# A change to a kernel

A Trainium2 kernel in Tile. Each change is traced through the code before it is run; then its result is given, and at the end why.

## The inputs

From the reference program:

~~~python
D_MODEL = 2048
BATCH = 1
SEQ = 512
DEPTH = 1
H_A = 8
DQK_A = 128
DV_A = 256
D_A = H_A * DV_A
QK_A = H_A * DQK_A
CHUNK = 64
CONV_K = 4
H_B = 16
D_NOPE = 128
D_ROPE = 64
D_HQK = D_NOPE + D_ROPE
D_VB = 128
D_B = H_B * D_VB
Q_LORA = 512
KV_LORA = 512
Q_BLOCK = 128
ROPE_THETA = 10000.0
EPS = 1e-6
NEG_INF = -1e30
SPLIT_SIZES = (QK_A, QK_A, D_A, D_A, H_A, H_A, D_A, Q_LORA, KV_LORA, D_ROPE, D_B, D_MODEL, D_MODEL)
N_IN = sum(SPLIT_SIZES)
kernel_name = "hybrid_mlstm_mla_gated_block"
_drawn_inputs = setup_inputs
def setup_inputs(seed: int = 0) -> dict:
    key = jax.random.key(seed)
    ks = jax.random.split(key, 16)
    f32 = jnp.float32
    def nrm(k, shape, scale):
        return jax.random.normal(k, shape, f32) * scale
    x = nrm(ks[0], (BATCH, SEQ, D_MODEL), 1.0)
    positions = (jax.random.randint(ks[1], (BATCH, 1), 0, 1024, dtype=jnp.int32)
                 + jnp.arange(SEQ, dtype=jnp.int32)[None, :])
    norm_g = 1.0 + nrm(ks[2], (DEPTH, D_MODEL), 0.02)
    w_in = nrm(ks[3], (DEPTH, D_MODEL, N_IN), D_MODEL ** -0.5)
    kb1, kb2 = jax.random.split(ks[4])
    gate_bias = jnp.concatenate([nrm(kb1, (DEPTH, H_A), 0.1),
                                 jnp.linspace(3.0, 6.0, H_A, dtype=f32)[None, :] + nrm(kb2, (DEPTH, H_A), 0.1)], axis=-1)
    conv_w = nrm(ks[5], (DEPTH, CONV_K, 2 * QK_A), CONV_K ** -0.5)
    mlstm_norm_g = 1.0 + nrm(ks[6], (DEPTH, D_A), 0.02)
    w_a = nrm(ks[7], (DEPTH, D_A, D_MODEL), D_A ** -0.5)
    q_lat_g = 1.0 + nrm(ks[8], (DEPTH, Q_LORA), 0.02)
    kv_lat_g = 1.0 + nrm(ks[9], (DEPTH, KV_LORA), 0.02)
    w_uq = nrm(ks[10], (DEPTH, Q_LORA, H_B * D_HQK), Q_LORA ** -0.5)
    w_ukv = nrm(ks[11], (DEPTH, KV_LORA, H_B * (D_NOPE + D_VB)), KV_LORA ** -0.5)
    q_norm_g = 1.0 + nrm(ks[12], (DEPTH, D_HQK), 0.02)
    k_norm_g = 1.0 + nrm(ks[13], (DEPTH, D_HQK), 0.02)
    w_b = nrm(ks[14], (DEPTH, D_B, D_MODEL), D_B ** -0.5)
    w_out = nrm(ks[15], (DEPTH, D_MODEL, D_MODEL), D_MODEL ** -0.5)
    return {"x": x, "positions": positions, "norm_g": norm_g, "w_in": w_in, "gate_bias": gate_bias,
            "conv_w": conv_w, "mlstm_norm_g": mlstm_norm_g, "w_a": w_a, "q_lat_g": q_lat_g,
            "kv_lat_g": kv_lat_g, "w_uq": w_uq, "w_ukv": w_ukv, "q_norm_g": q_norm_g,
            "k_norm_g": k_norm_g, "w_b": w_b, "w_out": w_out}
def setup_inputs(seed=0):
    import zlib
    import numpy as np
    out = dict(_drawn_inputs(seed))
    spreads = {}
    factors = {'norm_g': 7.557,
     'mlstm_norm_g': 8.0,
     'q_lat_g': 8.0,
     'kv_lat_g': 8.0,
     'q_norm_g': 8.0,
     'k_norm_g': 8.0}
    for name, (base, spread) in spreads.items():
        noise = np.random.default_rng([zlib.crc32(name.encode()), seed]).standard_normal(out[name].shape)
        drawn = base * np.exp(spread * noise) if base else spread * noise
        out[name] = __import__('jax').numpy.asarray(drawn.astype(out[name].dtype))
    for name, factor in factors.items():
        out[name] = (out[name] * factor).astype(out[name].dtype)
    return out
~~~

## The kernel

This version passes the check below. Parts that the changes do not touch are left out, as marked.

~~~python
# ... lines 1 to 5 stand in the diff
from concourse import mybir
from concourse._compat import with_exitstack
F32 = mybir.dt.float32
F32R = mybir.dt.float32r
BF16 = mybir.dt.bfloat16
I32 = mybir.dt.int32
AF = mybir.ActivationFunctionType
ALU = mybir.AluOpType
AX = mybir.AxisListType
P = 128
S = 512
T = S // P
D = 2048
KD = D // P
EPS = 1e-6
MASKED = -1e30
H_A, DK_A, DV_A = 8, 128, 256
H_B, DN, DR, DVB = 16, 128, 64, 128
DHQ = DN + DR
LORA = 512
KL = LORA // P
# ... lines 27 to 32 stand in the diff
    tc: tile.TileContext,
    x, positions, norm_g, w_in, gate_bias, conv_w, mlstm_norm_g, w_a,
    q_lat_g, kv_lat_g, w_uq, w_ukv, q_norm_g, k_norm_g, w_b, w_out,
    ident_c, tri_c, mask_c, freq_c,
    out,
    probe=None,
):
    nc = tc.nc
    V, A, G, PE, SP = nc.vector, nc.scalar, nc.gpsimd, nc.tensor, nc.sync
    cst = ctx.enter_context(tc.tile_pool(name="cst", bufs=1))
    hp = ctx.enter_context(tc.tile_pool(name="hp", bufs=1))
    wp = ctx.enter_context(tc.tile_pool(name="wp", bufs=1))
    bp = ctx.enter_context(tc.tile_pool(name="bp", bufs=NB_BIG))
    tp = ctx.enter_context(tc.tile_pool(name="tp", bufs=NB_T))
    sp = ctx.enter_context(tc.tile_pool(name="sp", bufs=4))
    pa = ctx.enter_context(tc.tile_pool(name="pa", bufs=NB_ACC, space=bass.MemoryType.PSUM))
    pb = ctx.enter_context(tc.tile_pool(name="pb", bufs=NB_AUX, space=bass.MemoryType.PSUM))
    dp = ctx.enter_context(tc.tile_pool(name="dp", bufs=1, space=bass.MemoryType.DRAM))
    uid = [0]
    def nm(s):
        uid[0] += 1
        return f"{s}_{uid[0]}"
    def const(shape, dt, name):
        return cst.tile(shape, dt, tag=name, name=name)
    def big(shape, dt, name):
        return bp.tile(shape, dt, tag="big", name=nm(name))
    def tmp(n, name, dt=F32):
        return tp.tile([P, 516], dt, tag="tmp", name=nm(name))[:, :n]
    def small(shape, name, bufs=None):
        return sp.tile(shape, F32, tag=name, name=nm(name), bufs=bufs)
    def acc():
        return pa.tile([P, 512], F32, tag="acc", name=nm("acc"))
    def aux():
        return pb.tile([P, 512], F32, tag="aux", name=nm("aux"))
    def f32(ap):
        return ap.bitcast(F32)
    def split(dst_hi, dst_lo, src):
        A.copy(dst_hi, src)
        V.tensor_tensor(dst_lo, src, f32(dst_hi), ALU.subtract)
    def split_scaled(dst_hi, dst_lo, src, scale):
        A.activation(dst_hi, src, AF.Copy, scale=scale)
        V.scalar_tensor_tensor(dst_lo, src, scale, f32(dst_hi), ALU.mult, ALU.subtract)
    def mm3(ps, lh, ll, rh, rl, start, stop):
        PE.matmul(ps, lh, rh, start=start, stop=False)
        PE.matmul(ps, lh, rl, start=False, stop=False)
        PE.matmul(ps, ll, rh, start=False, stop=stop)
    def rsqrt(dst, a, n):
        y = small([P, n], "rs_y")
        t = small([P, n], "rs_t")
        G.tensor_tensor(y, a, mhalf[:, :n], ALU.pow)
        G.tensor_tensor(t, a, y, ALU.mult)
        G.tensor_tensor(t, t, y, ALU.mult)
        G.tensor_scalar(t, t, -0.5, 1.5, ALU.mult, ALU.add)
        G.tensor_tensor(dst, t, y, ALU.mult)
    def load_w(src, col, width, kn):
        per = max(1, 512 // width)
        hi = lo = None
        for k in range(kn):
            if k % per == 0:
                raw = wp.tile([P, per, width], F32, tag="raw", name=nm("raw"), bufs=NB_RAW)
                SP.dma_start(
                    raw,
                    src[k * P:(k + per) * P, col:col + width].rearrange("(r p) c -> p r c", p=P),
                )
                hi = wp.tile([P, per, width], F32R, tag="whi", name=nm("whi"), bufs=NB_W)
                lo = wp.tile([P, per, width], F32R, tag="wlo", name=nm("wlo"), bufs=NB_L)
                split(hi, lo, raw)
            yield hi[:, k % per, :], lo[:, k % per, :]
    def proj_tok(weights, width, lhs, kn, evac):
        ps = [acc() for _ in range(T)]
        for k, (wh, wl) in enumerate(weights):
            lh, ll = lhs(k)
# ... lines 105 to 112 stand in the diff
            rh, rl = rhs(k)
# ... lines 114 to 121 stand in the diff
    SP.dma_start(ng, norm_g.rearrange("o (k p) -> p (o k)", p=P))
    hT = {}
    ssx = const([P, KD, T], F32, "ssx")
    junk = const([P, 512], BF16, "junk")
    def make_h(k):
        xr = wp.tile([P, T, P], F32, tag="raw", name=nm("xr"), bufs=NB_RAW)
        SP.dma_start(xr, x[0, :, k * P:(k + 1) * P].rearrange("(t p) c -> p t c", p=P))
        ps = aux()
        for t in range(T):
            PE.transpose(ps[:, t * P:(t + 1) * P], xr[:, t, :], ident)
        hi = hp.tile([P, S], F32R, tag=f"hh{k}", name=nm("hh"))
        lo = hp.tile([P, S], F32R, tag=f"hl{k}", name=nm("hl"))
        split_scaled(hi, lo, ps, ng[:, k:k + 1])
        hT[k] = (hi, lo)
        sq = tmp(512, "sq")
        G.tensor_tensor(sq, xr.rearrange("p t c -> p (t c)"), xr.rearrange("p t c -> p (t c)"), ALU.mult)
        V.tensor_reduce(ssx[:, k, :], sq.rearrange("p (t c) -> p t c", t=T), AX.X, ALU.add)
    def get_h(k):
# ... lines 140 to 142 left out
    wg_raw = const([P, KD, 16], F32, "wg_raw")
    cq = [big([P, 2, 512], F32, "cq") for _ in range(2)]
    ckv = [big([P, 2, 512], F32, "ckv") for _ in range(2)]
    misc = const([P, T, 80], F32, "misc")
    def evac_c(g):
        def evac(t, ps):
            q, kv = cq[t // 2][:, t % 2, :], ckv[t // 2][:, t % 2, :]
            if g == 0:
                A.copy(q[:, 0:368], ps)
            elif g == 1:
                A.copy(q[:, 368:512], ps[:, 0:144])
                V.tensor_copy(kv[:, 0:224], ps[:, 144:368])
            else:
                A.copy(kv[:, 224:512], ps[:, 0:288])
                V.tensor_copy(misc[:, t, :], ps[:, 288:368])
        return evac
    def load_c2():
        for k in range(KD):
            raw = wp.tile([P, 352], F32, tag="raw", name=nm("raw"), bufs=NB_RAW)
            SP.dma_start(raw, w_in[k * P:(k + 1) * P, OFF_C + 736:OFF_C + 1088])
            hi = wp.tile([P, 368], F32R, tag="whi", name=nm("whi"), bufs=NB_W)
            lo = wp.tile([P, 368], F32R, tag="wlo", name=nm("wlo"), bufs=NB_L)
# ... lines 165 to 171 stand in the diff
    ones = const([P, P], F32, "ones")
    G.memset(ones, 1.0)
    msx = const([P, T], F32, "msx")
    V.tensor_reduce(msx, ssx.rearrange("p j t -> p t j"), AX.X, ALU.add)
    V.tensor_scalar(msx, msx, 1.0 / D, EPS, ALU.mult, ALU.add)
    r = const([P, T], F32, "r")
    rsqrt(r, msx, T)
    r_half = const([P, T], F32, "r_half")
    V.tensor_scalar(r_half, r, 0.5, None, ALU.mult)
    rB = const([P, S], F32, "rB")
    ps_r = aux()
    for t in range(T):
        dg = tmp(P, "diag")
# ... lines 185 to 191 stand in the diff
    SP.dma_start(mask_f, mask_c)
    maskb = const([P, P], BF16, "maskb")
    V.tensor_copy(maskb, mask_f)
    tri = const([P, P], F32, "tri")
    SP.dma_start(tri, tri_c)
    qlg = const([P, KL], F32, "qlg")
    SP.dma_start(qlg, q_lat_g.rearrange("o (k p) -> p (o k)", p=P))
    kvlg = const([P, KL], F32, "kvlg")
    SP.dma_start(kvlg, kv_lat_g.rearrange("o (k p) -> p (o k)", p=P))
    gqn = const([P, 1], F32, "gqn")
    SP.dma_start(gqn, q_norm_g[:, 0:DN].rearrange("o p -> p o"))
    gkn = const([P, 1], F32, "gkn")
    SP.dma_start(gkn, k_norm_g[:, 0:DN].rearrange("o p -> p o"))
    gqr = const([P, DR], F32, "gqr")
    SP.dma_start(gqr, q_norm_g[0:1, DN:DHQ].broadcast_to([P, DR]))
    gkr = const([P, DR], F32, "gkr")
    SP.dma_start(gkr, k_norm_g[0:1, DN:DHQ].broadcast_to([P, DR]))
    gbias = const([P, 16], F32, "gbias")
    SP.dma_start(gbias, gate_bias[0:1, :].broadcast_to([P, 16]))
    freq = const([P, 32], F32, "freq")
    SP.dma_start(freq, freq_c[0:1, :].broadcast_to([P, 32]))
    pos_i = const([P, T], I32, "pos_i")
    SP.dma_start(pos_i, positions.rearrange("o (t p) -> p (o t)", p=P))
    cw = const([P, KD, 4], F32, "cw")
    for j in range(4):
        SP.dma_start(cw[:, :, j], conv_w[0, j, :].rearrange("(k p) -> p k", p=P))
# ... lines 218 to 224 stand in the diff
    angf, jq, z2, sn = [ropes[0][:, a, :] for a in range(4)]
    cs, j4, qa = [ropes[1][:, a, :] for a in range(3)]
    ang = angf.rearrange("p (t f) -> p t f", t=T)
    for t in range(T):
        V.tensor_scalar(ang[:, t, :], freq, pos_f[:, t:t + 1], None, ALU.mult)
    MAGIC = 12582912.0
    V.tensor_scalar(jq, angf, float(np.float32(2.0 / math.pi)), MAGIC, ALU.mult, ALU.add)
    V.tensor_scalar(jq, jq, -MAGIC, None, ALU.add)
    rest = math.pi / 2
    parts = []
    for _ in range(4):
        m, e = math.frexp(rest)
        part = math.floor(m * 64) / 64 * 2.0 ** e
        parts.append(part)
        rest -= part
    parts.append(rest)
    for part in parts:
        V.scalar_tensor_tensor(angf, jq, -part, angf, ALU.mult, ALU.add)
# ... lines 243 to 246 left out
    for c in SC[1:]:
        V.scalar_tensor_tensor(sn, sn, c, z2, ALU.add, ALU.mult)
    V.scalar_tensor_tensor(sn, sn, 1.0, angf, ALU.bypass, ALU.mult)
    V.tensor_tensor(sn, sn, angf, ALU.add)
    V.tensor_scalar(cs, z2, CC[0], None, ALU.mult)
# ... lines 252 to 255 left out
    V.tensor_scalar(j4, j4, -MAGIC, None, ALU.add)
    V.scalar_tensor_tensor(j4, j4, -4.0, jq, ALU.mult, ALU.add)
    V.tensor_tensor(qa, j4, j4, ALU.mult)
    V.tensor_scalar(qa, qa, -1.0, 1.0, ALU.mult, ALU.add)
# ... lines 260 to 262 left out
    V.tensor_scalar(qb, qb, -1.0, 1.0, ALU.mult, ALU.add)
    V.tensor_tensor(qb, qb, j4, ALU.mult)
    sc_t = tmp(256, "sc_t").rearrange("p (a n) -> p a n", a=2)
# ... lines 266 to 269 left out
    V.tensor_tensor(cosf, cs, qa, ALU.mult)
    V.tensor_tensor(cosf, cosf, z2, ALU.subtract)
    V.tensor_tensor(z2, cs, qb, ALU.mult)
    V.tensor_tensor(sinf, sn, qa, ALU.mult)
    V.tensor_tensor(sinf, sinf, z2, ALU.add)
    def rope_tables(g, tab):
        ta, tb = tab[:, 0], tab[:, 1]
        g1 = g[:, 0:32].unsqueeze(1).broadcast_to([P, T, 32])
        g2 = g[:, 32:64].unsqueeze(1).broadcast_to([P, T, 32])
        G.tensor_tensor(ta[:, :, 0:32], cos_t, g1, ALU.mult)
        G.tensor_tensor(ta[:, :, 32:64], cos_t, g2, ALU.mult)
        V.scalar_tensor_tensor(tb[:, :, 0:32], sin_t, -1.0, g2, ALU.mult, ALU.mult)
        G.tensor_tensor(tb[:, :, 32:64], sin_t, g1, ALU.mult)
# ... lines 283 to 315 stand in the diff
    G.tensor_tensor(krt[:, :, 32:64], kr[:, :, 0:32], rkb[:, :, 32:64], ALU.mult)
# ... lines 317 to 323 stand in the diff
        def evac_q(t, ps):
            pv = ps.rearrange("p (u f) -> p u f", u=2)
            A.copy(qn[:, t], pv[:, :, 0:DN])
# ... lines 327 to 333 stand in the diff
        def evac_kv(t, ps):
            pv = ps.rearrange("p (u w f) -> p u w f", u=2, w=2)
            V.tensor_copy(kn[:, t], pv[:, :, 0, :])
# ... lines 337 to 343 stand in the diff
        rs = small([P, 2, T, 2], "rs")
        rsqrt(rs.rearrange("p a t u -> p (a t u)"), ms.rearrange("p a t u -> p (a t u)"), 16)
        srq = small([P, T, 2], "srq")
        G.tensor_scalar(srq, rs[:, 0], DHQ ** -0.5, None, ALU.mult)
        qro = tmp(512, "qro").rearrange("p (t u f) -> p t u f", t=T, u=2)
        qrt = tmp(512, "qrt").rearrange("p (t u f) -> p t u f", t=T, u=2)
        def ub(tab):
            return tab.unsqueeze(2).broadcast_to([P, T, 2, tab.shape[-1]])
        G.tensor_tensor(qro, qr, ub(rqa), ALU.mult)
        G.tensor_tensor(qrt[:, :, :, 0:32], qr[:, :, :, 32:64], ub(rqb[:, :, 0:32]), ALU.mult)
        G.tensor_tensor(qrt[:, :, :, 32:64], qr[:, :, :, 0:32], ub(rqb[:, :, 32:64]), ALU.mult)
        G.tensor_tensor(qro, qro, qrt, ALU.add)
# ... lines 356 to 372 stand in the diff
            PE.transpose(ps[:, t * P:(t + 1) * P], src(t), ident)
        o = big([P, 2, S], F32R, name)
        if scale is None:
            split(o[:, 0, :], o[:, 1, :], ps)
# ... lines 377 to 441 stand in the diff
    fp, ip = gt[:, :, 8:16], gt[:, :, 0:8]
    e = small([P, T, 8], "lg_e", bufs=1)
    V.scalar_tensor_tensor(e, fp, -1.0, fp, ALU.mult, ALU.max)
    A.activation(e, e, AF.Exp, scale=-1.0)
    zq = small([P, T, 8], "lg_z", bufs=1)
    V.tensor_scalar(zq, e, 2.0, None, ALU.add)
    V.reciprocal(zq, zq)
    V.tensor_tensor(zq, zq, e, ALU.mult)
    wq = small([P, T, 8], "lg_w", bufs=1)
    V.tensor_tensor(wq, zq, zq, ALU.mult)
    V.tensor_scalar(e, wq, 1.0 / 17.0, None, ALU.mult)
    for n in range(7, 0, -1):
        V.scalar_tensor_tensor(e, e, 1.0 / (2 * n + 1), wq, ALU.add, ALU.mult)
    V.scalar_tensor_tensor(e, e, 1.0, zq, ALU.add, ALU.mult)
    V.tensor_scalar(wq, fp, 0.0, None, ALU.min)
    lf = const([P, T, 8], F32, "lf")
    V.scalar_tensor_tensor(lf, e, -2.0, wq, ALU.mult, ALU.add)
    lfT = tmp(512, "lfT")[:8, :]
    iT = tmp(512, "iT")[:8, :]
    mT = tmp(512, "mT")[:8, :]
    nT = const([8, S], F32, "nT")
    ps = aux()
    ps2 = aux()
    for t in range(T):
        PE.transpose(ps[:8, t * P:(t + 1) * P], lf[:, t, :], ident)
        PE.transpose(ps2[:8, t * P:(t + 1) * P], gt[:, t, 0:8], ident)
    V.tensor_copy(lfT, ps[:8, :])
    V.tensor_copy(iT, ps2[:8, :])
    V.tensor_tensor_scan(mT, lfT, iT, 0.0, ALU.add, ALU.max)
    ps = aux()
    for t in range(T):
        PE.matmul(ps[:8, t * P:(t + 1) * P], lf[:, t, :], tri, start=True, stop=True)
    V.tensor_tensor(nT, mT, ps[:8, :], ALU.subtract)
    ps = aux()
    lff = lf.rearrange("p t h -> p (t h)")
    PE.matmul(ps[:, 0:32], tri, lff, start=True, stop=True)
    PE.matmul(ps[:, 32:64], ones, lff, start=True, stop=True)
    for t in range(T):
        PE.transpose(ps[:, 64 + 8 * t:72 + 8 * t], mT[:, t * P:(t + 1) * P], ident[:8, :8])
    gs = const([P, T, 8], F32, "gs")
    V.tensor_copy(gs.rearrange("p t h -> p (t h)"), ps[:, 32:64])
    emm = const([P, T, 8], F32, "emm")
    A.activation(emm.rearrange("p t h -> p (t h)"), ps[:, 64:96], AF.Exp, scale=-1.0)
    ab = const([P, T, T, 8], F32, "ab")
    for j in range(T):
# ... lines 487 to 523 stand in the diff
            G.memset(xp[:, 0:3], 0.0)
            V.tensor_tensor(xp[:, 3:515], ps, rB, ALU.mult)
            cv = tmp(512, "cv")
            V.tensor_scalar(cv, xp[:, 3:515], cw[:, k, 3:4], None, ALU.mult)
            for j in range(3):
                V.scalar_tensor_tensor(cv, xp[:, j:j + S], cw[:, k, j:j + 1], cv, ALU.mult, ALU.add)
            th = tmp(512, "th")
            A.activation(th, cv, AF.Tanh, scale=0.5)
            V.scalar_tensor_tensor(cv, th, 1.0, cv, ALU.add, ALU.mult)
# ... lines 533 to 541 stand in the diff
        G.memset(f32(vh[:, :, 257:258]), 0.0)
# ... lines 543 to 561 stand in the diff
        wd_b = big([P, 2, 256], F32, "wdb")
        pt_a = [big([P, 2, S], F32R, "sta") for _ in range(2)]
        pt_b = big([P, 2, 2, 256], F32R, "stb")
        def dst(j):
            if j < 2:
                return wd_a[:, j, j * P:], pt_a[0][:, j, j * P:], pt_a[1][:, j, j * P:]
            o = (j - 2) * P
            return wd_b[:, j - 2, o:], pt_b[:, 0, j - 2, o:], pt_b[:, 1, j - 2, o:]
        for j in range(T):
            wd, sh, sl = dst(j)
            n = S - j * P
            V.tensor_scalar(wd[:, 0:P], pn[:, j * P:(j + 1) * P], ab[:, j, j, h:h + 1], None, ALU.max)
            for i in range(j, T):
                o = (i - j) * P
                A.activation(wd[:, o:o + P], wd[:, 0:P] if i == j else pn[:, i * P:(i + 1) * P], AF.Exp,
                             bias=ab[:, j, i, h:h + 1], scale=-1.0)
            G.affine_select(wd[:, 0:P], wd[:, 0:P], [[1, P]], ALU.is_ge, 0.0, base=0, channel_multiplier=-1)
            ps = aux()
            jb = slice(j * P, (j + 1) * P)
            i0 = min(j * P, 256)
# ... lines 582 to 587 stand in the diff
            ps = aux()
            for j in range(i + 1):
                _, sh, sl = dst(j)
                o = slice((i - j) * P, (i - j + 1) * P)
# ... lines 592 to 597 stand in the diff
        V.reciprocal(den, den)
        ms = small([P, T], "msn")
        V.tensor_tensor(ms, ss, den, ALU.mult)
        V.scalar_tensor_tensor(ms, ms, 1.0 / DV_A, den, ALU.mult, ALU.mult)
        V.tensor_scalar(ms, ms, EPS, None, ALU.add)
        rs = small([P, T], "rsn")
        rsqrt(rs, ms, T)
        V.tensor_tensor(rs, rs, den, ALU.mult)
# ... lines 606 to 611 stand in the diff
                PE.transpose(ps[:, t * P:(t + 1) * P], og[:, t, s * P:(s + 1) * P], ident)
# ... lines 613 to 634 stand in the diff
            hi = hp.tile([P, S], F32R, tag=f"hh{k}", name=nm("yh"))
            lo = hp.tile([P, S], F32R, tag=f"hl{k}", name=nm("yl"))
            split(hi, lo, u_t[k // 2][:, k % 2, :])
            yT[k] = (hi, lo)
        return yT[k]
    for n in range(4):
        nb = slice(n * 512, (n + 1) * 512)
        def evac_out(t, ps):
            xo = tmp(512, "xo")
# ... lines 644 to 650 stand in the diff
def _constants():
    theta = np.float32(-math.log(10000.0)) * np.arange(0, DR, 2, dtype=np.float32) / np.float32(DR)
    freq = np.exp(theta.astype(np.float64)).astype(np.float32)
    i = np.arange(P)
    return {
        "ident_c": np.eye(P, dtype=np.float32),
        "tri_c": (i[:, None] <= i[None, :]).astype(np.float32),
# ... lines 658 to 660 left out
def kernel(**inputs):
    import concourse.bacc as _bacc
    from concourse.bass_utils import run_bass_kernel_spmd as _run
# ... lines 664 to 670 left out
    arrays.update({f"in_{n}": a for n, a in _constants().items()})
    for name, a in arrays.items():
        args.append(nc.dram_tensor(name, a.shape, mybir.dt.from_np(a.dtype), kind="ExternalInput").ap())
    args.append(nc.dram_tensor("out_0", (1, S, D), F32, kind="ExternalOutput").ap())
# ... lines 675 to 678 left out
~~~

## The check

Each version is built for the chip and then run in the instruction-level simulator with its race detector on. The run must end, and the outputs must be finite and agree with the reference within bounds. A version can fail by a data race, a semaphore race, a deadlock, NaN or inf, wrong values, a read of memory that it has not written, or a refusal by the build. The simulator fills memory that was never written with NaN and refuses most reads of bytes that still belong to an earlier tile. Tile gives a tile its slot at its first write; tiles of one tag take their slots in the order in which the code first writes them, while other ready work may be reordered; a deadlock over slots is found when the kernel is built.

## Change 1, to the kernel above

~~~diff
--- before.py
+++ after.py
@@ -1,5 +1,6 @@
 import math
 from contextlib import ExitStack
+from itertools import chain
 import numpy as np
 import concourse.bass as bass
 import concourse.tile as tile
@@ -27,6 +28,7 @@
 OFF_QA, OFF_KA, OFF_VA, OFF_OA, OFF_IF, OFF_ZA = 0, 1024, 2048, 4096, 6144, 6160
 OFF_C, OFF_ZB, OFF_GA, OFF_GB = 8208, 9296, 11344, 13392
 NB_RAW, NB_W, NB_L, NB_BIG, NB_T, NB_ACC, NB_AUX = 4, 3, 2, 24, 5, 5, 3
+Y0, Y1, Y2, Y3 = 5000, 5000, 4000, 15000
 @with_exitstack
 def hybrid_kernel(
     ctx: ExitStack,
@@ -105,8 +107,11 @@
             for t in range(T):
                 mm3(ps[t][:, :width], lh[:, t * P:(t + 1) * P], ll[:, t * P:(t + 1) * P], wh, wl,
                     k == 0, k == kn - 1)
+            if k < kn - 1:
+                yield T * 3 * width
         for t in range(T):
             evac(t, ps[t][:, :width])
+        yield T * 3 * width
     def proj_ch(weights, nsub, rhs, kn, evac):
         ps = [acc() for _ in range(nsub)]
         for k, (wh, wl) in enumerate(weights):
@@ -114,8 +119,21 @@
             for s in range(nsub):
                 mm3(ps[s], wh[:, s * P:(s + 1) * P], wl[:, s * P:(s + 1) * P], rh, rl,
                     k == 0, k == kn - 1)
+            if k < kn - 1:
+                yield nsub * 3 * S
         for s in range(nsub):
             evac(s, ps[s])
+        yield nsub * 3 * S
+    def drain(gen):
+        for _ in gen:
+            pass
+    def weave(main, filler):
+        for want in main:
+            while want > 0:
+                got = next(filler, None)
+                if got is None:
+                    break
+                want -= got
     ident = const([P, P], F32, "ident")
     SP.dma_start(ident, ident_c)
     ng = const([P, KD], F32, "ng")
@@ -165,7 +183,7 @@
             split(hi[:, :352], lo[:, :352], raw)
             split(hi[:, 352:368], lo[:, 352:368], wg_raw[:, k, :])
             yield hi, lo
-    proj_tok(load_w(w_in, OFF_C, 368, KD), 368, get_h, KD, evac_c(0))
+    drain(proj_tok(load_w(w_in, OFF_C, 368, KD), 368, get_h, KD, evac_c(0)))
     SP.dma_start(wg_raw, w_in[:, OFF_IF:OFF_IF + 16].rearrange("(k p) c -> p k c", p=P))
     mhalf = const([P, 32], F32, "mhalf")
     G.memset(mhalf, -0.5)
@@ -185,7 +203,7 @@
         V.tensor_scalar(dg, ident, r[:, t:t + 1], None, ALU.mult)
         PE.matmul(ps_r[:, t * P:(t + 1) * P], ones, dg, start=True, stop=True)
     A.copy(rB, ps_r)
-    proj_tok(load_w(w_in, OFF_C + 368, 368, KD), 368, get_h, KD, evac_c(1))
+    drain(proj_tok(load_w(w_in, OFF_C + 368, 368, KD), 368, get_h, KD, evac_c(1)))
     identb = const([P, P], BF16, "identb")
     V.tensor_copy(identb, ident)
     mask_f = tmp(P, "mask_f")
@@ -218,7 +236,31 @@
     mgh = const([P, KD], F32, "mgh")
     SP.dma_start(mgh, mlstm_norm_g.rearrange("o (k p) -> p (o k)", p=P))
     V.tensor_scalar(mgh, mgh, 0.5, None, ALU.mult)
-    proj_tok(load_c2(), 368, get_h, KD, evac_c(2))
+    latT = [[], []]
+    def latent(i, c, gain):
+        ss = small([P, T], "ssl")
+        for t in range(T):
+            A.activation(junk, c[t // 2][:, t % 2, :], AF.Square, accum_out=ss[:, t:t + 1])
+        G.tensor_scalar(ss, ss, 1.0 / LORA, None, ALU.mult)
+        ms = small([P, T], "msl")
+        G.tensor_scalar(ms, msx, EPS, None, ALU.mult)
+        G.tensor_tensor(ms, ms, ss, ALU.add)
+        sc = small([P, T], "scl")
+        rsqrt(sc, ms, T)
+        for t in range(T):
+            V.tensor_scalar(c[t // 2][:, t % 2, :], c[t // 2][:, t % 2, :], sc[:, t:t + 1], None, ALU.mult)
+        yield 12000
+        for k in range(KL):
+            ps = aux()
+            for t in range(T):
+                PE.transpose(ps[:, t * P:(t + 1) * P], c[t // 2][:, t % 2, k * P:(k + 1) * P], ident)
+            lt = big([P, 2, S], F32R, "lat")
+            split_scaled(lt[:, 0, :], lt[:, 1, :], ps, gain[:, k:k + 1])
+            latT[i].append((lt[:, 0, :], lt[:, 1, :]))
+            yield 2000
+    group = proj_tok(load_c2(), 368, get_h, KD, evac_c(2))
+    weave(latent(0, cq, qlg), group)
+    drain(group)
     pos_f = const([P, T], F32, "pos_f")
     V.tensor_copy(pos_f, pos_i)
     ropes = [tmp(512, "rope").rearrange("p (a n) -> p a n", a=4) for _ in range(2)]
@@ -283,33 +325,13 @@
         return ta, tb
     rqa, rqb = rope_tables(gqr, const([P, 2, T, DR], F32, "rq"))
     rka, rkb = rope_tables(gkr, tmp(512, "rk").rearrange("p (a t f) -> p a t f", a=2, t=T))
-    krs2 = tmp(512, "kr").rearrange("p (a t f) -> p a t f", a=2, t=T)
-    kr, krt = krs2[:, 0], krs2[:, 1]
+    kr_t = tmp(512, "kr").rearrange("p (a t f) -> p a t f", a=2, t=T)
+    kr, krt = kr_t[:, 0], kr_t[:, 1]
     for t in range(T):
         V.tensor_scalar(kr[:, t, :], misc[:, t, 0:64], r[:, t:t + 1], None, ALU.mult)
     ssr = const([P, T], F32, "ssr")
-    ssl = small([P, 2, T], "ssl", bufs=1)
     for t in range(T):
-        A.activation(junk, cq[t // 2][:, t % 2, :], AF.Square, accum_out=ssl[:, 0, t:t + 1])
-        A.activation(junk, ckv[t // 2][:, t % 2, :], AF.Square, accum_out=ssl[:, 1, t:t + 1])
         A.activation(junk[:, :DR], kr[:, t, :], AF.Square, accum_out=ssr[:, t:t + 1])
-    msl = small([P, 2, T], "msl", bufs=1)
-    V.tensor_scalar(ssl, ssl, 1.0 / LORA, None, ALU.mult)
-    V.scalar_tensor_tensor(msl, msx.unsqueeze(1).broadcast_to([P, 2, T]), EPS, ssl, ALU.mult, ALU.add)
-    scl = small([P, 2, T], "scl", bufs=1)
-    rsqrt(scl.rearrange("p a t -> p (a t)"), msl.rearrange("p a t -> p (a t)"), 2 * T)
-    latT = [[], []]
-    for i, (c, gain) in enumerate(((cq, qlg), (ckv, kvlg))):
-        for t in range(T):
-            V.tensor_scalar(c[t // 2][:, t % 2, :], c[t // 2][:, t % 2, :], scl[:, i, t:t + 1], None, ALU.mult)
-    for i, (c, gain) in enumerate(((cq, qlg), (ckv, kvlg))):
-        for k in range(KL):
-            ps = aux()
-            for t in range(T):
-                PE.transpose(ps[:, t * P:(t + 1) * P], c[t // 2][:, t % 2, k * P:(k + 1) * P], ident)
-            lt = big([P, 2, S], F32R, "lat")
-            split_scaled(lt[:, 0, :], lt[:, 1, :], ps, gain[:, k:k + 1])
-            latT[i].append((lt[:, 0, :], lt[:, 1, :]))
     krope = const([P, T, DR], F32, "krope")
     G.tensor_tensor(krope, kr, rka, ALU.mult)
     G.tensor_tensor(krt[:, :, 0:32], kr[:, :, 32:64], rkb[:, :, 0:32], ALU.mult)
@@ -317,7 +339,7 @@
     G.tensor_tensor(krope, krope, krt, ALU.add)
     gb_d = [dp.tile([P, 2, S], F32, tag=f"gb{p}", name=f"gb{p}") for p in range(8)]
     ga_d = [dp.tile([P, 2, S], F32, tag=f"ga{p}", name=f"ga{p}") for p in range(8)]
-    def pair_proj(p):
+    def pair_proj(p, c):
         qn = big([P, T, 2, DN], F32, "qn")
         qr = tmp(512, "qr").rearrange("p (t u f) -> p t u f", t=T, u=2)
         ss = small([P, 2, T, 2], "ss")
@@ -327,7 +349,7 @@
             V.tensor_copy(qr[:, t], pv[:, :, DN:DHQ])
             for u in range(2):
                 A.activation(junk[:, :DHQ], pv[:, u, :], AF.Square, accum_out=ss[:, 0, t, u:u + 1])
-        proj_tok(load_w(w_uq, p * 384, 384, KL), 384, lambda k: latT[0][k], KL, evac_q)
+        yield from proj_tok(load_w(w_uq, p * 384, 384, KL), 384, lambda k: latT[0][k], KL, evac_q)
         kn = big([P, T, 2, DN], F32, "kn")
         vh = big([P, T, 2, DVB], F32R, "vh")
         vl = big([P, T, 2, DVB], F32R, "vl")
@@ -337,7 +359,7 @@
             split(vh[:, t], vl[:, t], pv[:, :, 1, :])
             for u in range(2):
                 A.activation(junk[:, :DN], pv[:, u, 0, :], AF.Square, accum_out=ss[:, 1, t, u:u + 1])
-        proj_tok(load_w(w_ukv, p * 512, 512, KL), 512, lambda k: latT[1][k], KL, evac_kv)
+        yield from proj_tok(load_w(w_ukv, p * 512, 512, KL), 512, lambda k: latT[1][k], KL, evac_kv)
         ms = small([P, 2, T, 2], "ms")
         V.tensor_tensor(ss[:, 1], ss[:, 1], ssr.unsqueeze(2).broadcast_to([P, T, 2]), ALU.add)
         V.tensor_scalar(ms, ss, 1.0 / DHQ, EPS, ALU.mult, ALU.add)
@@ -356,17 +378,16 @@
         krs = tmp(512, "krs").rearrange("p (t u f) -> p t u f", t=T, u=2)
         G.tensor_tensor(krs, ub(krope), rs[:, 1].unsqueeze(3).broadcast_to([P, T, 2, DR]), ALU.mult)
         G.tensor_tensor(kn, kn, rs[:, 1].unsqueeze(3).broadcast_to([P, T, 2, DN]), ALU.mult)
-        return dict(qn=qn, kn=kn, vh=vh, vl=vl, qro=qro, krs=krs, srq=srq)
-    def pair_gate(p):
-        gz = big([P, 2, S], F32, "gz")
+        c.update(qn=qn, kn=kn, vh=vh, vl=vl, qro=qro, krs=krs, srq=srq)
+    def pair_gate(p, c):
+        gz = c["gz"] = big([P, 2, S], F32, "gz")
         def evac(s, ps):
             zz = tmp(512, "zz")
             V.tensor_tensor(zz, ps, rB, ALU.mult)
             th = tmp(512, "th")
             A.activation(th, zz, AF.Tanh, scale=0.5)
             V.scalar_tensor_tensor(gz[:, s, :], th, 1.0, zz, ALU.add, ALU.mult)
-        proj_ch(load_w(w_in, OFF_ZB + p * 256, 256, KD), 2, get_h, KD, evac)
-        return gz
+        yield from proj_ch(load_w(w_in, OFF_ZB + p * 256, 256, KD), 2, get_h, KD, evac)
     def transposed(src, scale, name):
         ps = aux()
         for t in range(T):
@@ -377,65 +398,112 @@
         else:
             split_scaled(o[:, 0, :], o[:, 1, :], ps, scale)
         return o
-    def pair_rope(c):
-        c["qrT"] = transposed(lambda t: c["qro"][:, t].rearrange("p u f -> p (u f)"), None, "qrT")
-        c["krT"] = transposed(lambda t: c["krs"][:, t].rearrange("p u f -> p (u f)"), None, "krT")
-    def head_attn(p, u, c, gz):
-        if True:
-            qrT, krT = c["qrT"], c["krT"]
-            qnT = transposed(lambda t: c["qn"][:, t, u, :], gqn[:, 0:1], "qnT")
-            knT = transposed(lambda t: c["kn"][:, t, u, :], gkn[:, 0:1], "knT")
-            ur = slice(u * DR, (u + 1) * DR)
-            pt_a = [big([P, 2, S], F32R, "pta") for _ in range(2)]
-            pt_b = big([P, 2, 2, 256], F32R, "ptb")
-            G.memset(f32(pt_b[:, :, 1, 0:P]), 0.0)
-            for i in range(T):
-                n = max(256, (i + 1) * P)
-                ib = slice(i * P, (i + 1) * P)
-                ps = aux()
-                mm3(ps[:, :n], qnT[:, 0, ib], qnT[:, 1, ib], knT[:, 0, :n], knT[:, 1, :n], True, False)
-                mm3(ps[:, :n], qrT[ur, 0, ib], qrT[ur, 1, ib], krT[ur, 0, :n], krT[ur, 1, :n], False, False)
-                PE.matmul(ps[:, ib], identb, maskb, start=False, stop=True)
-                n = (i + 1) * P
-                nmx = small([P, 1], "nmx")
-                V.tensor_reduce(nmx, ps[:, :n], AX.X, ALU.max, negate=True)
-                sc = c["srq"][:, i, u:u + 1]
-                V.tensor_tensor(nmx, nmx, sc, ALU.mult)
-                pr = tmp(512, "pr")
-                l = small([P, 1], "l")
-                A.activation(pr[:, :n], ps[:, :n], AF.Exp, bias=nmx, scale=sc, accum_out=l)
-                V.reciprocal(l, l)
-                V.tensor_scalar(pr[:, :n], pr[:, :n], l, None, ALU.mult)
-                ps = aux()
-                for j in range(i + 1):
-                    PE.transpose(ps[:, j * P:(j + 1) * P], pr[:, j * P:(j + 1) * P], ident)
-                pv = ps.rearrange("p (j i) -> p j i", i=P)
-                na = min(2, i + 1)
-                split(pt_a[0][:, 0:na, ib], pt_a[1][:, 0:na, ib], pv[:, 0:na, :])
-                if i >= 2:
-                    nb = i - 1
-                    ob = slice(i * P - 256, i * P - 256 + P)
-                    split(pt_b[:, 0, 0:nb, ob], pt_b[:, 1, 0:nb, ob], pv[:, 2:2 + nb, :])
-            po = aux()
-            for j in range(T):
-                if j < 2:
-                    s0 = j * P
-                    rh, rl = pt_a[0][:, j, s0:], pt_a[1][:, j, s0:]
+    def scores(c, u, i):
+        h = c[u]
+        ur = slice(u * DR, (u + 1) * DR)
+        n = max(256, (i + 1) * P)
+        ib = slice(i * P, (i + 1) * P)
+        qnT, knT, qrT, krT = h["qnT"], h["knT"], c["qrT"], c["krT"]
+        ps = aux()
+        mm3(ps[:, :n], qnT[:, 0, ib], qnT[:, 1, ib], knT[:, 0, :n], knT[:, 1, :n], True, False)
+        mm3(ps[:, :n], qrT[ur, 0, ib], qrT[ur, 1, ib], krT[ur, 0, :n], krT[ur, 1, :n], False, False)
+        PE.matmul(ps[:, ib], identb, maskb, start=False, stop=True)
+        n = (i + 1) * P
+        nmx = small([P, 1], "nmx")
+        V.tensor_reduce(nmx, ps[:, :n], AX.X, ALU.max, negate=True)
+        sc = c["srq"][:, i, u:u + 1]
+        V.tensor_tensor(nmx, nmx, sc, ALU.mult)
+        pr = h[i] = tmp(512, "pr")
+        l = small([P, 1], "l")
+        A.activation(pr[:, :n], ps[:, :n], AF.Exp, bias=nmx, scale=sc, accum_out=l)
+        V.reciprocal(l, l)
+        V.tensor_scalar(pr[:, :n], pr[:, :n], l, None, ALU.mult)
+    def probs_t(c, u, i):
+        h = c[u]
+        ib = slice(i * P, (i + 1) * P)
+        if i == 0:
+            h["pa"] = [big([P, 2, S], F32R, "pta") for _ in range(2)]
+            h["pb"] = big([P, 2, 2, 256], F32R, "ptb")
+            G.memset(f32(h["pb"][:, :, 1, 0:P]), 0.0)
+        pt_a, pt_b = h["pa"], h["pb"]
+        pr = h.pop(i)
+        ps = aux()
+        for j in range(i + 1):
+            PE.transpose(ps[:, j * P:(j + 1) * P], pr[:, j * P:(j + 1) * P], ident)
+        pv = ps.rearrange("p (j i) -> p j i", i=P)
+        na = min(2, i + 1)
+        split(pt_a[0][:, 0:na, ib], pt_a[1][:, 0:na, ib], pv[:, 0:na, :])
+        if i >= 2:
+            nb = i - 1
+            ob = slice(i * P - 256, i * P - 256 + P)
+            split(pt_b[:, 0, 0:nb, ob], pt_b[:, 1, 0:nb, ob], pv[:, 2:2 + nb, :])
+    def values(p, c, u):
+        pt_a, pt_b = c[u]["pa"], c[u]["pb"]
+        po = aux()
+        for j in range(T):
+            if j < 2:
+                s0 = j * P
+                rh, rl = pt_a[0][:, j, s0:], pt_a[1][:, j, s0:]
+            else:
+                s0 = 256
+                rh, rl = pt_b[:, 0, j - 2, :], pt_b[:, 1, j - 2, :]
+            mm3(po[:, s0:], c["vh"][:, j, u, :], c["vl"][:, j, u, :], rh, rl, j == 0, j == T - 1)
+        go = tmp(512, "go")
+        V.tensor_tensor(go, po, c["gz"][:, u, :], ALU.mult)
+        SP.dma_start(gb_d[p][:, u, :], go)
+    def pair_attn(p, c):
+        for u in range(2):
+            c[u] = dict(
+                qnT=transposed(lambda t: c["qn"][:, t, u, :], gqn[:, 0:1], "qnT"),
+                knT=transposed(lambda t: c["kn"][:, t, u, :], gkn[:, 0:1], "knT"),
+            )
+            if u == 0:
+                c["qrT"] = transposed(lambda t: c["qro"][:, t].rearrange("p u f -> p (u f)"), None, "qrT")
+                c["krT"] = transposed(lambda t: c["krs"][:, t].rearrange("p u f -> p (u f)"), None, "krT")
+        yield Y0
+        for step in ("S00 S01", "X00 S02", "X01 S03", "X02 S10", "X03 S11", "O0 X10 S12", "X11 S13", "X12", "X13", "O1"):
+            for w in step.split():
+                u = int(w[1])
+                if w[0] == "S":
+                    scores(c, u, int(w[2]))
+                elif w[0] == "X":
+                    probs_t(c, u, int(w[2]))
                 else:
-                    s0 = 256
-                    rh, rl = pt_b[:, 0, j - 2, :], pt_b[:, 1, j - 2, :]
-                mm3(po[:, s0:], c["vh"][:, j, u, :], c["vl"][:, j, u, :], rh, rl, j == 0, j == T - 1)
-            go = tmp(512, "go")
-            V.tensor_tensor(go, po, gz[:, u, :], ALU.mult)
-            SP.dma_start(gb_d[p][:, u, :], go)
-    c, gz = pair_proj(0), pair_gate(0)
+                    values(p, c, u)
+            yield Y1
+    def reload(src):
+        res = []
+        for p in range(8):
+            hi = big([P, 2, S], F32R, "ghi")
+            lo = big([P, 2, S], F32R, "glo")
+            for s in range(2):
+                raw = wp.tile([P, S], F32, tag="raw", name=nm("raw"), bufs=NB_RAW)
+                SP.dma_start(raw, src[p][:, s, :])
+                split(hi[:, s, :], lo[:, s, :], raw)
+                res.append((hi[:, s, :], lo[:, s, :]))
+        return res
+    def gate_tanh(col, th):
+        def evac(s, ps):
+            V.tensor_tensor(th[s], ps, rB, ALU.mult)
+            A.activation(th[s], th[s], AF.Tanh, scale=0.5)
+        yield from proj_ch(load_w(w_in, col, 256, KD), 2, get_h, KD, evac)
+    u_t = []
+    def gate_b(d):
+        u_t.append(big([P, 2, S], F32, "u"))
+        yield from gate_tanh(OFF_GB + d * 256, [u_t[d][:, s, :] for s in range(2)])
+    cs = [dict() for _ in range(8)]
+    first = pair_gate(0, cs[0])
+    weave(latent(1, ckv, kvlg), first)
+    drain(pair_proj(0, cs[0]))
+    drain(first)
     for p in range(8):
-        c_next = pair_proj(p + 1) if p < 7 else None
-        pair_rope(c)
-        head_attn(p, 0, c, gz)
-        gz_next = pair_gate(p + 1) if p < 7 else None
-        head_attn(p, 1, c, gz)
-        c, gz = c_next, gz_next
+        if p < 7:
+            filler = chain(pair_proj(p + 1, cs[p + 1]), pair_gate(p + 1, cs[p + 1]))
+        else:
+            filler = chain(gate_b(0), gate_b(1))
+        weave(pair_attn(p, cs[p]), filler)
+        drain(filler)
+        cs[p] = None
     gt = small([P, T, 16], "gt", bufs=1)
     for t in range(T):
         V.scalar_tensor_tensor(gt[:, t, :], misc[:, t, 64:80], r[:, t:t + 1], gbias, ALU.mult, ALU.add)
@@ -487,37 +555,14 @@
         V.tensor_tensor(ab[:, j, j, :], ip[:, j, :], ps[:, 8 * j:8 * j + 8], ALU.subtract)
         for i in range(j + 1, T):
             V.tensor_tensor(ab[:, j, i, :], ab[:, j, i - 1, :], gs[:, i - 1, :], ALU.add)
-    def reload(src):
-        res = []
-        for p in range(8):
-            hi = big([P, 2, S], F32R, "ghi")
-            lo = big([P, 2, S], F32R, "glo")
-            for s in range(2):
-                raw = wp.tile([P, S], F32, tag="raw", name=nm("raw"), bufs=NB_RAW)
-                SP.dma_start(raw, src[p][:, s, :])
-                split(hi[:, s, :], lo[:, s, :], raw)
-                res.append((hi[:, s, :], lo[:, s, :]))
-        return res
-    def gate_tanh(col):
-        th = [tmp(512, "gth") for _ in range(2)]
-        def evac(s, ps):
-            V.tensor_tensor(th[s], ps, rB, ALU.mult)
-            A.activation(th[s], th[s], AF.Tanh, scale=0.5)
-        proj_ch(load_w(w_in, col, 256, KD), 2, get_h, KD, evac)
-        return th
-    u_t = []
-    gB = None
+    gB = reload(gb_d)
     for d in range(8):
-        th = gate_tanh(OFF_GB + d * 256)
-        if gB is None:
-            gB = reload(gb_d)
-        u = big([P, 2, S], F32, "u")
-        def evac_b(s, ps, th=th, u=u):
-            V.scalar_tensor_tensor(u[:, s, :], th[s], 1.0, ps, ALU.add, ALU.mult)
-        proj_ch(load_w(w_b, d * 256, 256, KD), 2, lambda k: gB[k], KD, evac_b)
-        u_t.append(u)
-    def conv_qk(p, base, blk):
-        res = []
+        if d >= len(u_t):
+            drain(gate_b(d))
+        def evac_b(s, ps, u=u_t[d]):
+            V.scalar_tensor_tensor(u[:, s, :], u[:, s, :], 1.0, ps, ALU.add, ALU.mult)
+        drain(proj_ch(load_w(w_b, d * 256, 256, KD), 2, lambda k: gB[k], KD, evac_b))
+    def conv_qk(p, base, blk, res):
         def evac(s, ps):
             k = blk + 2 * p + s
             xp = tmp(516, "xp")
@@ -533,9 +578,8 @@
             o = big([P, 2, S], F32R, "qkT")
             split(o[:, 0, :], o[:, 1, :], cv)
             res.append(o)
-        proj_ch(load_w(w_in, base + p * 256, 256, KD), 2, get_h, KD, evac)
-        return res
-    def head_proj(h):
+        yield from proj_ch(load_w(w_in, base + p * 256, 256, KD), 2, get_h, KD, evac)
+    def head_proj(h, c):
         vh = big([P, T, 258], F32R, "vh")
         vl = big([P, T, 258], F32R, "vl")
         G.memset(f32(vh[:, :, 256:257]), 1.0)
@@ -543,19 +587,20 @@
         G.memset(f32(vl[:, :, 256:258]), 0.0)
         def evac_v(t, ps):
             split_scaled(vh[:, t, 0:256], vl[:, t, 0:256], ps, r[:, t:t + 1])
-        proj_tok(load_w(w_in, OFF_VA + h * 256, 256, KD), 256, get_h, KD, evac_v)
+        yield from proj_tok(load_w(w_in, OFF_VA + h * 256, 256, KD), 256, get_h, KD, evac_v)
         og = big([P, T, 256], F32, "og")
         def evac_o(t, ps):
             A.activation(og[:, t, :], ps, AF.Tanh, scale=r_half[:, t:t + 1])
-        proj_tok(load_w(w_in, OFF_OA + h * 256, 256, KD), 256, get_h, KD, evac_o)
+        yield from proj_tok(load_w(w_in, OFF_OA + h * 256, 256, KD), 256, get_h, KD, evac_o)
         def evac_z(t, ps):
             tz = tmp(256, "tz")
             A.activation(tz, ps, AF.Tanh, scale=r_half[:, t:t + 1])
             V.scalar_tensor_tensor(tz, tz, 1.0, ps, ALU.add, ALU.mult)
             V.scalar_tensor_tensor(og[:, t, :], og[:, t, :], 1.0, tz, ALU.add, ALU.mult)
-        proj_tok(load_w(w_in, OFF_ZA + h * 256, 256, KD), 256, get_h, KD, evac_z)
-        return vh, vl, og
-    def head_mlstm(h, qT, kT, vh, vl, og):
+        yield from proj_tok(load_w(w_in, OFF_ZA + h * 256, 256, KD), 256, get_h, KD, evac_z)
+        c.update(vh=vh, vl=vl, og=og)
+    def head_mlstm(h, c):
+        qT, kT, vh, vl, og = (c[n] for n in ("qT", "kT", "vh", "vl", "og"))
         pn = aux()
         PE.matmul(pn, ident[:8, h:h + 1].broadcast_to([8, P]), nT, start=True, stop=True)
         wd_a = big([P, 2, S], F32, "wda")
@@ -582,6 +627,7 @@
             mm3(ps[:, i0:], kT[:, 0, jb], kT[:, 1, jb], qT[:, 0, i0:], qT[:, 1, i0:], True, True)
             V.scalar_tensor_tensor(wd, ps[:, j * P:], 0.25 * DK_A ** -0.5, wd, ALU.mult, ALU.mult)
             split(sh, sl, wd)
+            yield Y2
         num = big([P, T, 258], F32, "num")
         ss = small([P, T], "ssn")
         for i in range(T):
@@ -592,6 +638,7 @@
                 mm3(ps[:, :258], sh[:, o], sl[:, o], vh[:, j, :], vl[:, j, :], j == 0, j == i)
             A.copy(num[:, i, :], ps[:, :258])
             A.activation(junk[:, :256], ps[:, :256], AF.Square, accum_out=ss[:, i:i + 1])
+            yield Y2
         den = small([P, T], "den")
         V.scalar_tensor_tensor(den, num[:, :, 256], -1.0, num[:, :, 256], ALU.mult, ALU.max)
         V.tensor_tensor(den, den, emm[:, :, h], ALU.max)
@@ -606,6 +653,7 @@
         V.tensor_tensor(rs, rs, r, ALU.mult)
         for t in range(T):
             V.scalar_tensor_tensor(og[:, t, :], num[:, t, 0:256], rs[:, t:t + 1], og[:, t, :], ALU.mult, ALU.mult)
+        yield Y3
         for s in range(2):
             ps = aux()
             for t in range(T):
@@ -613,22 +661,37 @@
             go = tmp(512, "go")
             A.activation(go, ps, AF.Copy, scale=mgh[:, 2 * h + s:2 * h + s + 1])
             SP.dma_start(ga_d[h][:, s, :], go)
-    for p in range(4):
-        qs = conv_qk(p, OFF_QA, 0)
-        ks = conv_qk(p, OFF_KA, 8)
+    def pair_qk(p):
+        qs, ks = [], []
+        yield from conv_qk(p, OFF_QA, 0, qs)
+        yield from conv_qk(p, OFF_KA, 8, ks)
         for u in range(2):
-            h = 2 * p + u
-            head_mlstm(h, qs[u], ks[u], *head_proj(h))
-    gA = None
+            hs[2 * p + u].update(qT=qs[u], kT=ks[u])
+    hs = [dict() for _ in range(H_A)]
+    drain(chain(pair_qk(0), head_proj(0, hs[0])))
+    tha = {}
+    def gate_a(d):
+        tha[d] = [tmp(512, "gth") for _ in range(2)]
+        yield from gate_tanh(OFF_GA + d * 256, tha[d])
+    for h in range(H_A):
+        if h == H_A - 1:
+            filler = chain(gate_a(0))
+        elif h % 2:
+            filler = chain(pair_qk((h + 1) // 2), head_proj(h + 1, hs[h + 1]))
+        else:
+            filler = chain(head_proj(h + 1, hs[h + 1]))
+        weave(head_mlstm(h, hs[h]), filler)
+        drain(filler)
+        hs[h] = None
+    gA = reload(ga_d)
     for d in range(8):
-        th = gate_tanh(OFF_GA + d * 256)
-        if gA is None:
-            gA = reload(ga_d)
-        u = u_t[d]
+        if d not in tha:
+            drain(gate_a(d))
+        th, u = tha.pop(d), u_t[d]
         def evac_a(s, ps, th=th, u=u):
             V.scalar_tensor_tensor(th[s], th[s], 1.0, ps, ALU.add, ALU.mult)
             V.tensor_tensor(u[:, s, :], u[:, s, :], th[s], ALU.add)
-        proj_ch(load_w(w_a, d * 256, 256, KD), 2, lambda k: gA[k], KD, evac_a)
+        drain(proj_ch(load_w(w_a, d * 256, 256, KD), 2, lambda k: gA[k], KD, evac_a))
     yT = {}
     def get_y(k):
         if k not in yT:
@@ -644,7 +707,7 @@
             SP.dma_start(xo, x[0, t * P:(t + 1) * P, nb])
             V.scalar_tensor_tensor(xo, ps, 0.25, xo, ALU.mult, ALU.add)
             SP.dma_start(out[0, t * P:(t + 1) * P, nb], xo)
-        proj_tok(load_w(w_out, n * 512, 512, KD), 512, get_y, KD, evac_out)
+        drain(proj_tok(load_w(w_out, n * 512, 512, KD), 512, get_y, KD, evac_out))
 _INS = ["x", "positions", "norm_g", "w_in", "gate_bias", "conv_w", "mlstm_norm_g", "w_a",
         "q_lat_g", "kv_lat_g", "w_uq", "w_ukv", "q_norm_g", "k_norm_g", "w_b", "w_out"]
 _STACKED = {"w_in", "w_a", "w_uq", "w_ukv", "w_b", "w_out"}
~~~

### Trace

1. The diff, in order.
- Header: `chain` is imported, and `Y0..Y3` are plain numbers.
- `proj_tok` and `proj_ch` become generators. They yield after each k except the last, then once after `evac`. Tag `acc` is touched: 4 tiles for `proj_tok`, 2 for `nsub=2`.
- `drain` and `weave` are added. All three c-group calls are driven by them.
- `latent(i, c, gain)` replaces the shared normalisation of cq and ckv. Tags: ssl, msl, scl, rs_y, rs_t, aux, big. `latent(0)` is woven with `evac_c(2)`.
- The rope section loses ssl, msl and scl; `krs2` becomes `kr_t`.
- `pair_proj`, `pair_gate`, `scores`, `probs_t`, `values` and `pair_attn` split the attention. Tags: big, tmp, aux, acc, whi, wlo, raw, and small ones such as ss, ms, rs, srq, nmx and l.
- A prologue for pair 0 interleaves `first`, `latent(1)` and `pair_proj(0)`.
- `reload` and `gate_tanh` move up, and gate_b writes its tanh into the `u` tile.
- The mLSTM part becomes `pair_qk`, `head_proj` and `head_mlstm` generators; gate_a(0) fills the last head.
- `proj_ch` for w_a and `proj_tok` for w_out are drained.

2. Generator arithmetic. `proj_ch` over KD=16 with `nsub=2` gives 15 yields of `nsub * 3 * S` = 3072 and one more after evac. `next(filler, None)` returns None only on exhaustion, since every yield is a positive number. Are any trips lost? `drain` runs the rest, and after the last yield nothing of proj remains except the caller's tail, which `for _ in gen` also runs. Closed.

3. First weave: `latent(0, cq, qlg)` with `group`. Is cq complete? `q[:, 0:368]` is written at g=0 and `q[:, 368:512]` at g=1, both drained earlier. `group` writes kv and misc only. `msx` already exists and contains mean+EPS, and `ms = msx*EPS + ss/LORA` matches the removed expression. `mhalf` has 32 columns and `rsqrt` uses 4. `group` holds 4 of 5 acc slots, and latent takes only aux. `drain(group)` comes before any other projection, so no second acc holder exists. The G instructions touch SBUF only (ss, ms, msx). Closed.

4. Size. The small tags ssl, msl and scl go from one [P,2,T] slot each to four [P,T] slots: tiny growth. The PSUM pools stay at NB_ACC 5 plus NB_AUX 3, which is 8 banks of 2 KiB. Closed.

5. The prologue:
`first = pair_gate(0, cs[0])`
`weave(latent(1, ckv, kvlg), first)`
`drain(pair_proj(0, cs[0]))`
`drain(first)`
`latent(1)` yields 12000, then 2000 four times. For 12000: 12000-3072=8928, 5856, 2784, -288, so four calls. Each 2000 needs one call, for four more. Total 8 calls, so `first` has executed k=0..7 of 16 and is suspended. Its matmuls at k=0 had start True into two acc tiles, g0 and g1. Their evac comes only after k=15. Are they still live when `pair_proj(0)` starts? Yes: their remaining matmuls and both evac reads are traced at `drain(first)`, the last of the four lines. They hold 2 of the 5 acc slots.

6. `pair_proj(0)` runs `proj_tok(..., 384, latT[0], KL, evac_q)`, with `ps = [acc() for _ in range(T)]`. At k=0 it writes ps[0], ps[1], ps[2], ps[3] in turn. The slots for q0, q1 and q2 are the remaining three: 2+3=5. q3 would be a sixth live tile. Its slot must come from g0, g1, q0, q1 or q2.

7. Can q0, q1 or q2 be released first? Each is read by evac_q after k=3, so it needs the weights of k=0..3. Width 384 gives `per = max(1, 512 // 384)` = 1, so each k takes one raw, one whi and one wlo tile. wlo has NB_L=2 slots. The k=0 and k=1 tiles fill them. The k=2 tile needs the k=0 tile released, and the k=0 tile has a last reader in `mm3(ps[3]...)`, which waits for the q3 slot. So q0..q2 cannot finish before q3 gets a slot.

8. Can g0 or g1 be released first? Tile may move ready work ahead of the blocked matmul, so that escape must be tested. `first` resumes at k=8. Width 256 gives per=2, and 8 % 2 == 0, so k=8 needs a new raw, whi and wlo tile. Tiles of one tag are first written in code order, and the wlo tiles of `pair_proj(0)` (four for w_uq, four for w_ukv) come before the one for k=8. The third of those waits for the k=0 tile, by step 7. Had the suspension fallen on an odd k, one more k could have run from the tile in hand, still not all 16. So g0 and g1 are not released either.

9. The cycle: q3 first write -> a free acc slot -> evac of g0/g1 -> gate weights for k=8 -> w_uq weights for k=2 -> wlo slot of k=0 -> matmul into q3. No edge depends on timing, only on counts (2+4 against 5, and 2 wlo slots). Is an acc slot shareable? Each tile is [P,512] F32, a full 2 KiB bank, so no.

10. Does the earlier version avoid this? There `pair_proj(0)` ran to its end before `pair_gate(0)` began, so at most 4 live accs were ever required together. Consistent with it passing.

11. Remaining places, briefly. In the main loop, the filler is a `chain` of `pair_proj` then `pair_gate`, so one projection is open at a time, and `pair_attn` uses only aux: no acc excess there. In `pair_attn`, the lambdas over u are called immediately inside `transposed`, so u is right. `scores` S10 reads qrT with ur = 64:128 after both were built before `yield Y0`. The memset on pb is written at i=0, before `values`. gb_d is written for p=0..7 before `reload(gb_d)`.

12. gate_b puts the tanh in u, and evac_b reads and writes the same `u[:, s, :]` elementwise, as `(u+1)*ps`; the values are unchanged. `hs[...]` gets qT and kT in the pair_qk tail, run by drain before `head_mlstm`. The mLSTM main uses aux only, with `pn` held in one of 3 aux slots and ps in another, as formerly. The fillers there are sequential chains. Pressure on big in the attention loop stays a possible second slot fault, not needed for the finding.

13. Weighing. Values and operands show no fault up to the prologue. The prologue leaves a half-done `pair_gate(0)` holding two accs while a four-acc projection is placed before its remainder. This holds on every schedule, and the slot allocator meets it while the kernel is built. The forecast is a deadlock over the `acc` slots, closed through `wlo`.

Verdict before the run: it deadlocks (chance of passing: 4 in 100).

### Result

The version deadlocked.

~~~text
DeadlockException: Deadlock detected!
Tile whi_312_1641 (needed by I-1643, InstTensorCopy from kernel.py::72) is waiting for a slot of tag 'whi' of pool 'wp' (bufs=3); all of that tag's slots are held by whi_303_1587, whi_306_1605, whi_309_1623.
Tile wlo_310_1624 (needed by I-1626, InstTensorTensor from kernel.py::73) is waiting for a slot of tag 'wlo' of pool 'wp' (bufs=2); all of that tag's slots are held by wlo_304_1588, wlo_307_1606.
Tile raw_327_1716 (needed by I-1717, InstDMACopy from kernel.py::95) is waiting for a slot of tag 'raw' of pool 'wp' (bufs=4); all of that tag's slots are held by raw_308_1621, raw_311_1639, raw_321_1680, raw_324_1698.
Tile acc_301_1584 (needed by I-1600, InstMatmult from kernel.py::78) is waiting for a slot of tag 'acc' of pool 'pa' (bufs=5); all of that tag's slots are held by acc_273_1472, acc_274_1473, acc_298_1581, acc_299_1582, acc_300_1583.
If the tiles on a line above must be live at the same time, raise bufs= for their tag or give some of them another tag.
  line 738, in kernel: with tile.TileContext(nc) as tc:
~~~

## Trying a fix

Steps 5 to 9 found it: `acc_301` is q3; the suspended `pair_gate(0)` holds `acc_273` and `acc_274`, and q0 to q2 are `acc_298` to `acc_300`. `wlo_310`, for k=2, closes the cycle. The gate must finish before `pair_proj(0)` opens four accumulators.

~~~diff
--- before.py
+++ after.py
@@ -495,6 +495,6 @@
     first = pair_gate(0, cs[0])
     weave(latent(1, ckv, kvlg), first)
+    drain(first)
     drain(pair_proj(0, cs[0]))
-    drain(first)
     for p in range(8):
         if p < 7:
~~~

`latent(1)` stays woven with the gate, but the gate's two accumulators are evacuated before the four of `pair_proj(0)`, so at most four of five must be live together. No tile is added. The hidden risk is `big` and `tmp`: the attention loop reaches 8+3+6+3+4 = 24 of 24 `big` slots and 5 of 5 `tmp` slots in the `pair_proj` tail. Both counts just fit, as do the two `reload` calls at 16+8. Chance of passing: 88 in 100.

The patched version passed the check.

The run confirms that finishing the gate first cures the fault; the patched version was not run on a chip. The weave with `latent(1, ckv, kvlg)` stays and nothing else changes order. The pass does not bear out the forecast's "24 of 24 `big` slots": in code order, `qnT` and `knT` of the first head are last read by `S03`, before `kn`, `vh` and `vl` are first written after `S11`, so the loop's count peaks at 22.

## Why change 1 failed

The rule that decides the case is that a tag's tiles are first written in code order. It comes from the check's description; the counts come from the code. Reordering ready work cannot rescue a suspended projection whose remaining weight tiles are queued behind those of the blocked one, when the tag has too few slots for the blocked one's weight tiles.

The earlier kernel ran `pair_proj(0)` to its end before `pair_gate(0)` began, so at most four accumulators had to be live at once.

On a chip. The build stops while the instructions are being ordered, so no program exists and nothing reaches a chip.

The trace in hindsight. Steps 5 to 9 decided it, and they hold. Step 12 left "Pressure on big" open; the patched version keeps the attention and mLSTM loops unchanged and builds, so that doubt is closed for this version. The failing version never ran, as its build stopped. The value checks of steps 3, 11 and 12 concern lines that the patched version keeps, and its pass agrees with them.

To carry over. When projections become generators, count at each suspension point the accumulators that the suspended one still holds, add those of any projection that starts before it resumes, and compare with the tag's slots. Check also whether the suspended one's remaining weight tiles come later in the same tags.
